# A change to a kernel

A Trainium2 kernel in raw Bass. Each change is traced through the code before it is run; then its result is given, and at the end why.

## The inputs

From the reference program:

~~~python
D_MODEL = 1024
BATCH = 1
SEQ = 512
DEPTH = 1
POOL_WINDOWS = (2, 4, 8, 16)
POOL_GROUPS = len(POOL_WINDOWS)
POOL_GROUP_DIM = D_MODEL // 16
POOL_WIDTH = POOL_GROUPS * POOL_GROUP_DIM
ATTN_PATTERNS = ((128, 1), (512, 4), (2048, 16))
N_ATTN_GROUPS = len(ATTN_PATTERNS)
HEAD_DIM = 64
HEADS_PER_GROUP = 4
N_ATTN_HEADS = N_ATTN_GROUPS * HEADS_PER_GROUP
ATTN_WIDTH = N_ATTN_HEADS * HEAD_DIM
ATTN_OUT_WIDTH = HEADS_PER_GROUP * HEAD_DIM
ROPE_THETA = 10000.0
BLOCK = 128
N_BRANCHES = 2
IN_WIDTH = POOL_WIDTH + 3 * ATTN_WIDTH + N_BRANCHES * D_MODEL
D_FF = ((8 * D_MODEL // 3 + 255) // 256) * 256
N_MOD = 9
EPS = 1e-6
DEPTH_2 = 2
N_MIXERS = 2
N_CONV_LAYERS = (DEPTH_2 + N_MIXERS - 1) // N_MIXERS
N_ATTN_LAYERS = DEPTH_2 // N_MIXERS
CONV_WIDTH = 3
N_HEADS = 16
KV_LATENT = 128
N_IDX_HEADS = 8
IDX_DIM = 64
TOPK_MAX = 256
Q_BLOCK = 128
ATTN_IN_WIDTH = N_HEADS * KV_LATENT + KV_LATENT + N_IDX_HEADS * IDX_DIM + IDX_DIM + N_IDX_HEADS
N_BUCKETS = 32
def setup_inputs(seed=0):
    out = dict(first_inputs(seed))
    for name, value in second_inputs(seed + 1).items():
        if name != "x":
            out[name + "_2"] = value
    return out
def setup_inputs(seed=0):
    import zlib
    import numpy as np
    out = dict(_drawn_inputs(seed))
    spreads = {}
    factors = {'g_norm_ffn1': 4.297,
     'g_norm_mix': 4.205,
     'pool_scale': 2.729,
     'g_norm_ffn2': 4.483,
     'kv_norm_g_2': 8.0,
     'kidx_ln_g_2': 8.0,
     'kidx_ln_b_2': 8.0,
     'router_bg_2': 6.78,
     'router_be_2': 8.0}
    for name, (base, spread) in spreads.items():
        noise = np.random.default_rng([zlib.crc32(name.encode()), seed]).standard_normal(out[name].shape)
        drawn = base * np.exp(spread * noise) if base else spread * noise
        out[name] = __import__('jax').numpy.asarray(drawn.astype(out[name].dtype))
    for name, factor in factors.items():
        out[name] = (out[name] * factor).astype(out[name].dtype)
    return out
~~~

## The kernel

This version passes the check below. Parts that the changes do not touch are left out, as marked.

~~~python
from contextlib import ExitStack
import numpy as np
import concourse.bass as bass
from concourse import mybir
F32 = mybir.dt.float32
I32 = mybir.dt.int32
U32 = mybir.dt.uint32
F32R = mybir.dt.float32r
ALU = mybir.AluOpType
ACT = mybir.ActivationFunctionType
AXX = mybir.AxisListType.X
P = 128
# ... lines 13 to 31 left out
HEADS2 = 16
# ... lines 33 to 51 left out
MIX = 22
# ... lines 53 to 102 left out
        self.eng, self.sem, self.n = eng, sem, 0
# ... lines 104 to 108 left out
def build(nc, A, out):
    with ExitStack() as ctx:
# ... lines 111 to 113 left out
        def sem(name):
            if name not in _sems:
                _sems[name] = ctx.enter_context(nc.semaphore(name))
            return _sems[name]
# ... lines 118 to 129 left out
        gates = sb("gates", [P, 24])
# ... lines 131 to 152 left out
        bank = [ctx.enter_context(nc.psum_tensor(f"bank{i}", [P, 512], F32)) for i in range(8)]
        ident = keep[:, CC["ident"]:CC["ident"] + P]
        causal = keep[:, CC["causal"]:CC["causal"] + P]
        before = keep[:, CC["before"]:CC["before"] + P]
# ... lines 157 to 175 left out
        spread = nc.dram_tensor("bias_spread", [P, HEADS2, 640], F32, kind="Internal").ap()
        scratch = nc.dram_tensor("bias_rows", [HEADS2, 640], F32, kind="Internal").ap()
# ... lines 178 to 183 left out
        UP = (rounded(12288, KT, SEQ), rounded(16384, KT, SEQ))
# ... lines 185 to 258 left out
        Q2 = area(0, HEADS2, SEQ)
        TOE = area(8192, HEADS2, SEQ)
# ... lines 261 to 277 left out
        def probs(u):
            qb, h = u // HEADS2, u % HEADS2
# ... lines 280 to 283 left out
        def out_slot(name, q):
            return 4 * ((q + (name == "dsa_out")) % 2)
# ... lines 286 to 296 left out
        OUT_BANK = {"ffn0_out": 0, "mix_out": 3, "ffn1_out": 10, "conv_out": 17, "dsa_out": 20}
# ... lines 298 to 361 left out
        for c, n in [(7, 4)] + [(c, 6 + 2 * c) for c in range(7)] + [(8, MIX), (9, MIX)]\
                + [(10 + g, MIX + 2 + 2 * g) for g in range(8)]:
# ... lines 364 to 377 left out
        latent_index = [(tall(A["attn_w_in"], HEADS2 * LATENT, LATENT), 0, LATENT),
                        (tall(A["attn_w_in"], HEADS2 * LATENT + LATENT + IDX_HEADS * IDX_DIM, 72), LATENT, LATENT + 72)]
        stream_b.append((latent_index, KT, LATENT + 72, "kv_mm", TT))
        for n in range(2):
            stream_b.append((tall(A["attn_w_in"], (HEADS2 + 1) * LATENT + 256 * n, 256), KT, 256, "qi_mm", 2 * n + 2))
        for c in range(8):
            stream_b.append((tall(A["attn_w_in"], 256 * c, 256), KT, 256, "dsa_q", 2 * c + 2))
        outs(stream_b, "dsa_out", A["attn_w_out"], HEADS2)
# ... lines 386 to 398 left out
        def slot_b(n):
            if n < 4:
                return 2 + n
            return 4 - 2 * (n % 2 == 0) if n < first["dsa_out"] else (n - first["dsa_out"]) % RING
# ... lines 403 to 405 left out
        for which in "ab":
            for n, slot in enumerate(slots[which]):
                if which == "a" and n == first["branch"]:
                    held[0], held[1], held[4], held[5] = [("mix_tile", MIX + v) for v in (14, 16, 16, 16)]
                if which == "b" and n == first["dsa_out"]:
# ... lines 411 to 416 left out
        splits, split_at = [], {}
        for name, which, ns in [
# ... lines 419 to 421 left out
                ("gates", "a", [mix_at[10 + g] for g in range(8)]),
# ... lines 423 to 429 left out
                ("dsa_out", "b", range(first["dsa_out"], first["dsa_out"] + 8))]:
# ... lines 431 to 433 left out
        for name, m in (("ffn0", KT), ("ffn0_out", 2 * FT), ("mix", KT), ("mix_out", KT), ("ffn1", 2 * KT), ("ffn1_out", 2 * FT),
                        ("conv", 2 * KT), ("conv_out", KT), ("dsa_q", TT),
                        ("dsa_out", 2 * HEADS2)):
            tiles_at[name] = n_
            n_ += m
        def high(i):
# ... lines 440 to 442 left out
            m, g = i - split_at["mix"], i - split_at["gates"]
# ... lines 444 to 453 left out
            if i >= split_at["dsa_out"]:
                buf = WHI[:, (i - split_at["dsa_out"]) % WBUF, 0:nk * cols]
# ... lines 456 to 460 left out
        def high_free(i):
            g = i - split_at["gates"]
            if 0 <= g < 3:
                return ("mix_tile", MIX) if g else None
# ... lines 465 to 488 left out
        OUTS = ("ffn0_out", "mix_out", "ffn1_out", "conv_out", "dsa_out")
# ... lines 490 to 496 left out
        def _(sp):
# ... lines 498 to 526 left out
            for layer in range(2):
                used = last_use["ab"[layer]]
                name = ("conv_out", "dsa_out")[layer]
# ... lines 530 to 537 left out
                sp.wait_ge(sem("t_low"), tiles_at[name] + (2 * HEADS2 if layer else KT))
# ... lines 539 to 587 left out
        def _(pool):
# ... lines 589 to 624 left out
            pool.wait_ge(sem("mix_evac"), 6)
# ... lines 626 to 645 left out
            for layer in range(2):
# ... lines 647 to 658 left out
                else:
# ... lines 660 to 665 left out
                    pool.dma_start(scratch, VB[0:HEADS2]).then_inc(sem("bias_dma"), 16)
# ... lines 667 to 669 left out
                    shifted = bass.AP(spread.tensor, P - 1, [[HEADS2 * 640 - 1, P], [640, HEADS2], [1, SEQ]])
# ... lines 671 to 673 left out
                    for i in range(HEADS2, 4 * HEADS2):
                        qb, h = i // HEADS2, i % HEADS2
                        n = (qb + 1) * P
                        if i >= HEADS2 + 3:
# ... lines 678 to 687 left out
                    for t in range(TT):
                        pool.tensor_tensor(HT[:, t], HT[:, t], ROW2, ALU.add).then_inc(sem("resid"), 1)
        @block.scalar
        def _(act):
# ... lines 692 to 703 left out
            def weights_high(i, j=None, more=0):
                which, n = splits[i]
                landed(act, which, n, more)
                if i >= WBUF and high_free(i):
                    s, v = high_free(i)
                    act.wait_ge(sem(s), v if j is None else j)
                buf, nk, cols = high(i)
                A_(buf, ring[:, slots[which][n], 0:nk * cols], ACT.Copy).then_inc(sem("w_high"), 1)
            def tile_high(dst, src):
                A_(dst, src, ACT.Copy).then_inc(sem("t_high"), 1)
            def out_high(name, kts, rhs, dst, ready, norm_no=None, staged=False):
                n = 2 * -(-kts // 4)
                for q in range(n):
                    if name == "mix_out" and q == 1:
                        pass
                    elif q or name == "mix_out":
                        weights_high(split_at[name] + q)
# ... lines 721 to 728 left out
                    if name == "mix_out" and q == 1:
                        weights_high(split_at[name] + q)
# ... lines 731 to 736 left out
            def norm(i, shift, split=False):
# ... lines 738 to 742 left out
                if i == 1:
                    weights_high(split_at["mix"])
                for k in range(KT):
                    act.wait_ge(sem("normed"), 8 * i + k + 1)
                    if split:
                        A_(UP[0][:, k], U[:, k], ACT.Identity, bias=shift(k)).then_inc(sem("t_high"), 1)
# ... lines 749 to 765 left out
            def first_norm():
# ... lines 767 to 775 left out
                def tile(k):
                    act.wait_ge(sem("normed"), k + 1)
                    A_(UP[0][:, k], U[:, k], ACT.Identity, bias=mod[:, k:k + 1]).then_inc(sem("t_high"), 1)
# ... lines 779 to 793 left out
            def ffn(i):
# ... lines 795 to 799 left out
                weights_high(s0 + 2)
                for j in range(2):
                    tile(j, j)
                weights_high(s0 + 3)
# ... lines 804 to 806 left out
                with act.Fori(0, 3) as it:
                    for r in range(3):
                        more = it * (16 if i else 32)
                        weights_high(s0 + 4 + 2 * r, it * 6 + (base + 2 * r + 2), more)
                        for s in range(2):
                            tile(it * 6 + (2 + 2 * r + s), s)
                        weights_high(s0 + 5 + 2 * r, it * 6 + (base + 2 * r + 4), more)
                weights_high(s0 + 22)
# ... lines 815 to 824 left out
                out_high(f"ffn{i}_out", FT, lambda k: G[:, k], UP, ready, 1 + 2 * i, True)
# ... lines 826 to 896 left out
            def moe(l):
# ... lines 898 to 904 left out
                def residual_back(t):
# ... lines 906 to 909 left out
                    x.then_inc(sem("resid"), 1)
# ... lines 911 to 922 left out
                    act.wait_ge(sem("turn_xtp"), i * 2 + 1)
                    for k in range(4):
                        x = A_(XW[:, k], bank[2][:, P * k:P * k + P], ACT.Identity, scale=gpart[:, l, k:k + 1],
                               bias=gpart[:, 2 + l, k:k + 1])
                    x.then_inc(sem("turn_xw"), 1)
                def spread_back(i):
                    act.wait_ge(sem("turn_oht"), i + 1)
                    A_(WL, bank[3][:, 0:1], ACT.Copy).then_inc(sem("turn_wl"), 1)
                    evac(OHT, bank[2][:], "turn_back")
                def gate_part(i, p):
                    act.wait_ge(sem("turn_ab"), i * 2 + (p + 1))
                    A_(SA[:, p], bank[p][:, 0:P], ACT.Silu).then_inc(sem("turn_silu"), 1)
                def turned(i):
                    for p in range(2):
                        act.wait_ge(sem("turn_tp"), i * 2 + (p + 1))
                        evac(HM[:, p], bank[p][:, 256:384], "turn_ht")
                def weighted(i):
                    act.wait_ge(sem("turn_wl"), i + 1)
                    for h in range(2):
                        act.wait_ge(sem("turn_y"), i * 2 + (h + 1))
                        A_(YH[:, h], bank[4 + h][:], ACT.Copy, scale=WL).then_inc(sem("turn_yh"), 1)
                def one_turn(i, more):
                    gate_part(i, 0)
                    spread_back(i)
                    gate_part(i, 1)
                    if more:
                        gathered(i + 1)
                    turned(i)
                    if more:
                        rows_low(i + 1)
                    weighted(i)
                i0 = first_turn(act, l)
                gathered(i0)
                rows_low(i0)
                one_turn(i0, True)
                act.wait_ge(sem("moe_plan"), l + 1)
                n = last_turn(act, l)
                with act.Fori(i0 + 1, n) as i:
                    one_turn(i, True)
                one_turn(n, False)
                return n
            first_norm()
            ffn(0)
            norm(1, lambda k: mod[:, 24 + k:25 + k])
            act.wait_ge(sem("angles"), 1)
            A_(sinT, TB[:, 0], ACT.Sin, scale=turn_sign).then_inc(sem("tables"), 1)
            A_(cosT, TB[:, 1], ACT.Sin).then_inc(sem("tables"), 1)
            weights_high(split_at["mix"] + 1)
            weights_high(split_at["mix"] + 2)
            def halves_swapped(r, src):
                if r >= 2:
                    act.wait_ge(sem("rope"), r - 1)
                for at in range(0, P, 32):
                    A_(bank[4 + r % 2][at:at + 32, :], src[at ^ 32:(at ^ 32) + 32, :], ACT.Copy)
            for m in range(MIX):
                act.wait_ge(sem("mix_tile"), m + 1)
                src = bank[m % 4][:]
                if 6 <= m < 18:
                    halves_swapped(m - 6, bank[m % 4])
                if m < 4:
                    evac(V[:, 0, m], src[:, 0:256], "mix_evac")
                elif m < 6:
                    evac(PB[:, m - 4, 16:528], src, "mix_evac")
                elif m < 12:
                    act.wait_ge(sem("tables"), 2)
                    evac(Q[:, m - 6], src, "mix_evac")
                elif m < 18:
                    evac(K[:, m - 12], src, "mix_evac")
                else:
                    evac(V[:, 1:3, m - 18], src.rearrange("p (g n) -> p g n", g=2), "mix_evac")
                if m % 2 and 5 <= m < 18:
                    weights_high(split_at["mix"] + (m + 1) // 2)
            weights_high(split_at["gates"] + 1)
            for k in range(2):
                act.wait_ge(sem("yp_mm"), k + 1)
                A_(YP[:, k], bank[6 + k][:], ACT.Copy, scale=col("pool_scale", k)).then_inc(sem("yp"), 1)
            def branch_gate(g):
                act.wait_ge(sem("mix_tile"), MIX + g + 1)
                A_(GT[:, g], bank[7][:], ACT.Sigmoid).then_inc(sem("mix_evac"), 1)
            def exponential(p):
                for s in range(2):
                    u = 2 * p + s
                    act.wait_ge(sem("att_max"), u + 1)
                    A_(S1[:, u % 4], S1[:, u % 4], ACT.Exp, bias=small[:, u:u + 1],
                       accum_out=small[:, 16 + u:17 + u]).then_inc(sem("att_e"), 1)
            def scaled(p):
                for s in range(2):
                    u = 2 * p + s
                    act.wait_ge(sem("att_ri"), u + 1)
                    A_(S1[:, u % 4], S1[:, u % 4], ACT.Copy, scale=small[:, 32 + u:33 + u]).then_inc(sem("att_p"), 1)
            def turned(p):
                act.wait_ge(sem("att_tp"), p + 1)
                act.wait_ge(sem("att_pv"), 2 * p)
# ... lines 1016 to 1023 stand in the diff
                branch_gate(2 * p - 1)
                scaled(p)
                turned(p - 1)
                if p < 7:
                    weights_high(split_at["gates"] + p + 1)
                branch_gate(2 * p)
            turned(7)
            branch_gate(15)
            out_high("mix_out", KT, lambda k: MG[:, k], UP_MIX, lambda k: act.wait_ge(sem("merged"), k + 1), 2)
            weights_high(split_at["ffn1"])
            weights_high(split_at["ffn1"] + 1)
            def square(i, th, d):
                act.wait_ge(sem("h"), half_count(i, d, th))
                C = half_tokens(th)
                A_(U[:, 4 + d, C], H[:, 4 + d, C], ACT.Square).then_inc(sem("squares"), 1)
            def root(i, th):
                act.wait_ge(sem("sumsq"), 2 * i - 2 + th)
                A_(small[:, 48 + 2 * th:50 + 2 * th], HALF_SUMS[th], ACT.Sqrt, scale=1.0 / D,
                   bias=epsc[:, 0:1]).then_inc(sem("root"), 1)
            def tile_half(i, th, n):
                k, C = TILES[i][n], half_tokens(th)
                act.wait_ge(sem("normed"), 16 * (i - 1) + 8 * th + n + 1)
                if i == 3 and th == 0 and n in (0, 2, 6):
                    act.wait_ge(sem("ffn1_out_used"), {0: 10, 2: 11, 6: 12}[n])
                shift = mod[:, 48 + k:49 + k] if i == 2 else epsc[:, 2:3]
                A_(UP[0][:, k, C], U[:, k, C], ACT.Identity, bias=shift).then_inc(sem("t_high"), 1)
            def norm_in_halves(i):
                A_(small[:, 56:57], epsc[:, 0:1], ACT.Sqrt)
                for d in range(4):
                    square(i, 0, d)
                if i == 2:
                    square(i, 1, 0)
                    root(i, 0)
                    square(i, 1, 1)
                    square(i, 1, 2)
                    tile_half(i, 0, 0)
                else:
                    root(i, 0)
                    tile_half(i, 0, 0)
                    for d in range(3):
                        square(i, 1, d)
                square(i, 1, 3)
                for n in range(1, 4):
                    tile_half(i, 0, n)
                root(i, 1)
                for n in range(4, KT):
                    tile_half(i, 0, n)
                for n in range(KT):
                    tile_half(i, 1, n)
            norm_in_halves(2)
            ffn(1)
            for i in range(2):
                weights_high(split_at["conv"] + i)
            norm_in_halves(3)
            weights_high(split_at["conv"] + 2)
            def conv_ready(k):
                act.wait_ge(sem("conv_bc"), k + 1)
                if k == 4:
                    act.wait_ge(sem("conv_b"), 8)
            def residual(g):
                act.wait_ge(sem("side_tp"), g + 2)
                evac(HT[:, g // 2, 512 * (g % 2):512 * (g % 2) + 512], bank[6 + g % 2][:], "side_out")
            for d in range(KT):
                act.wait_ge(sem("conv_c"), d + 1)
                if d >= 2:
                    act.wait_ge(sem("conv_u"), d - 1)
                evac(CG[:, d % 2], bank[3 * (d % 2)][:], "conv_cg")
                if d:
                    residual(d - 1)
# ... lines 1093 to 1095 left out
                if d % 2:
                    for i in range(3 if d < 7 else 1):
                        weights_high(split_at["conv"] + 3 * (d // 2 + 1) + i)
            residual(7)
            out_high("conv_out", KT, lambda k: BC[:, k], UP, lambda k: conv_ready(k), staged=True)
# ... lines 1101 to 1103 left out
            weights_high(split_at["dsa_qi"])
            weights_high(split_at["dsa_qi"] + 1)
            weights_high(split_at["dsa_q"])
            act.wait_ge(sem("var"), 1)
            A_(DS[:, 216:224], DS[:, 192:200], ACT.Sqrt).then_inc(sem("sdev"), 1)
            for t in range(4):
                act.wait_ge(sem("qi_mm"), t + 1)
                evac(QI[:, t], bank[t][:], "qi")
                if t == 1:
                    weights_high(split_at["dsa_q"] + 1)
            def query(h):
                act.wait_ge(sem("dsa_q"), h + 1)
                A_(Q2[:, h], query_bank(h)[:], ACT.Copy, scale=-LATENT ** -0.5).then_inc(sem("q2"), 1)
# ... lines 1117 to 1131 left out
            for h in range(2, HEADS2):
                if h % 2 == 0 and h < 14:
                    weights_high(split_at["dsa_q"] + h // 2 + 1)
                query(h)
            units = [(qb, h) for qb in range(TT) for h in range(HEADS2)]
            for i in range(len(units) + 3):
# ... lines 1138 to 1157 left out
                if i == 3 * HEADS2:
                    weights_high(split_at["dsa_out"])
            act.wait_ge(sem("att_tp"), ATT["tp"] + 64)
            out_high("dsa_out", HEADS2, lambda k: Q2[:, k], UP,
# ... lines 1162 to 1165 left out
        def _(dve):
# ... lines 1167 to 1206 left out
            def modulated_gates(i):
                a = 24 * i
                st.did(TSc(gates[:, 8 * i:8 * i + 8], mod[:, a + 16:a + 24], (0.5, 1.0, 0.5)[i], None, ALU.mult))
# ... lines 1210 to 1218 left out
            def out_low(name, kts, rhs, pair, first_half, presum=None, idle={}, half_at=None, staged=False):
                n = 2 * -(-kts // 4)
                m = tiles_at[name]
                for q in range(n):
                    if q in idle:
                        idle[q]()
                    by_halves = presum in (2, 3)
                    if q == (half_at or n // 2 + 1) and not by_halves:
                        first_half()
                    if q:
                        weights_low(split_at[name] + q)
                    if name != "mix_out" and (kts > KT or q < n // 2):
                        k0 = 4 * (q % (n // 2))
                        for k in range(k0, min(k0 + 4, kts)):
                            if q or not (staged or name == "dsa_out"):
                                tile_low(m, pair, out_slot(name, q) + k - k0, rhs(k))
                            m += 1
                    if by_halves and q == n // 2:
                        first_half()
                    if presum is not None and q == min(n // 2 + 2, n - 1):
                        dve.wait_ge(sem("squares"), H_AT[presum] + 4)
                        st.did(TTn(U[:, 0], U[:, 0], U[:, 1], ALU.add))
                        st.did(TTn(U[:, 2], U[:, 2], U[:, 3], ALU.add))
                        st.wait()
                        TTn(U[:, 0], U[:, 0], U[:, 2], ALU.add).then_inc(sem("presum"), 1)
# ... lines 1244 to 1248 left out
            def norm(i, gain, parts_of=None, shift=None):
                roots(i)
                dve.wait_ge(sem("rstd"), i + 1)
                def rest(k):
                    dve.wait_ge(sem("t_high"), tiles_at[parts_of] + k + 1)
                    high_part = UP[0][:, k].bitcast(F32)
                    if shift is None:
                        i = TTn(UP[1][:, k], U[:, k], high_part, ALU.subtract)
                    else:
                        i = STT(out=UP[1][:, k], in0=U[:, k], scalar=shift(k), in1=high_part,
# ... lines 1259 to 1267 left out
            def ffn(i):
# ... lines 1269 to 1327 left out
                out_low(f"ffn{i}_out", FT, lambda k: G[:, k], UP,
# ... lines 1329 to 1335 left out
            def gated_add(name, n, gate, half):
                for d in range(4):
                    k = 4 * half + d
                    bank_ready(name, n, half, d)
                    STT(out=H[:, k], in0=bank[k ^ out_first(name)][:], scalar=gates[:, gate + k:gate + k + 1], in1=H[:, k],
# ... lines 1341 to 1456 left out
            def rest_of(k):
                dve.wait_ge(sem("t_high"), tiles_at["ffn0"] + k + 1)
                STT(out=UP[1][:, k], in0=U[:, k], scalar=mod[:, k:k + 1], in1=UP[0][:, k].bitcast(F32),
# ... lines 1460 to 1504 left out
            for r in range(12):
# ... lines 1506 to 1508 left out
                dve.wait_ge(sem("mix_evac"), r + 7)
# ... lines 1510 to 1517 left out
            dve.wait_ge(sem("yp"), 2)
# ... lines 1519 to 1548 left out
            weights_low(split_at["gates"] + 1)
            for p in range(8):
# ... lines 1551 to 1554 left out
                if 1 <= p < 7:
                    weights_low(split_at["gates"] + p + 1)
            mixed(7)
            dve.wait_ge(sem("att_y"), 8)
            dve.wait_ge(sem("mix_evac"), MIX + 16)
# ... lines 1560 to 1573 left out
            out_low("mix_out", KT, lambda k: MG[:, k], UP_MIX, lambda: gated_add("mix_out", 2, 8, 0), 2)
            def gated_half(i, th, d):
# ... lines 1576 to 1581 left out
                STT(out=H[:, k, C], in0=bank[d + 4 * (1 - th)][:, 0:256], scalar=gates[:, gate + k:gate + k + 1], in1=H[:, k, C],
# ... lines 1583 to 1595 left out
            def rest_half(i, th, n):
                k, C = TILES[i][n], half_tokens(th)
                dve.wait_ge(sem("t_high"), tiles_at[{2: "ffn1", 3: "conv"}[i]] + 8 * th + n + 1)
                part = UP[0][:, k, C].bitcast(F32)
                if i == 2:
                    x = STT(out=UP[1][:, k, C], in0=U[:, k, C], scalar=mod[:, 48 + k:49 + k], in1=part,
                            op0=ALU.add, op1=ALU.subtract)
                else:
                    x = TTn(UP[1][:, k, C], U[:, k, C], part, ALU.subtract)
# ... lines 1605 to 1663 left out
            def deep_out(name, n, j, half, tiles=range(TT)):
                for t in tiles:
                    bank_ready(name, n, half, t)
                    deep_add(j, t, half, bank[4 * half + t][:])
            out_low("conv_out", KT, lambda k: BC[:, k], UP, lambda: None, staged=True)
            dve.wait_ge(sem("side_out"), 9)
            deep_out("conv_out", 2, 0, 0)
            layer_norm(0, lambda t: deep_out("conv_out", 2, 0, 1, (t,)))
            def moe(l):
# ... lines 1673 to 1806 left out
                def collect(i, start=False):
# ... lines 1808 to 1810 left out
                    for t in range(TT):
                        if start:
                            dve.wait_ge(sem("resid"), 8 * l + t + 1)
# ... lines 1814 to 1856 left out
            TSc(VB[0:HEADS2, 0:512], bank[2][0:HEADS2, :], -1.0, None, ALU.mult).then_inc(sem("vb"), 1)
            TSc(VB[0:HEADS2, 512:640], bank[3][0:HEADS2, 0:P], 0.0, -NEG, ALU.mult, ALU.add).then_inc(sem("vb"), 1)
# ... lines 1859 to 1899 left out
            st.wait()
            for t in range(TT):
                nc.vector.tensor_copy(KI[:, t, 0:64], KI[:, t, 64:128]).then_inc(sem("ki"), 1)
            weights_low(split_at["dsa_q"] + 1)
            m = 0
            for qb in range(1, TT):
                n = (qb + 1) * P
                acc = SM[:, qb - 1, 0:n]
                for h in range(IDX_HEADS):
                    dve.wait_ge(sem("idx_relu"), m + 1)
                    w = W8[:, qb, h:h + 1]
                    if h == 0:
                        TSc(acc, IR[:, m % 2, 0:n], w, None, ALU.mult).then_inc(sem("idx_acc"), 1)
                    else:
                        STT(out=acc, in0=IR[:, m % 2, 0:n], scalar=w, in1=acc, op0=ALU.mult, op1=ALU.add)\
                            .then_inc(sem("idx_acc"), 1)
                    m += 1
                    dve.wait_ge(sem("idx_acc"), m)
                st.did(TTn(acc[:, n - P:n], acc[:, n - P:n], causal, ALU.add))
            st.wait()
            for r in range(TOPK // 8):
                if r in (0, 4, 7, 9, 12, 14):
                    weights_low(split_at["dsa_q"] + 2 + (0, 4, 7, 9, 12, 14).index(r))
                for qb in range(1, TT):
                    acc = SM[:, qb - 1, 0:(qb + 1) * P]
                    st.did(nc.vector.max(DS[:, 224 + 8 * qb:232 + 8 * qb], acc))
                st.wait()
                for qb in range(1, TT):
                    acc = SM[:, qb - 1, 0:(qb + 1) * P]
                    st.did(nc.vector.match_replace(acc, DS[:, 224 + 8 * qb:232 + 8 * qb], acc, TAKEN))
                st.wait()
            for qb in range(1, TT):
                n = (qb + 1) * P
                TSc(MASK[:, qb - 1, 0:n], SM[:, qb - 1, 0:n], TAKEN / 2, -NEG, ALU.is_gt, ALU.mult)\
                    .then_inc(sem("mask"), 1)
            units = [(qb, h) for qb in range(TT) for h in range(HEADS2)]
            dve.wait_ge(sem("bias_dma"), 80)
            for i in range(len(units) + 8):
                if i < len(units):
                    qb, h = units[i]
                    n = (qb + 1) * P
                    S = S2[:, i % 4, 0:n]
                    dve.wait_ge(sem("att_mm"), ATT["mm"] + i + 1)
                    if i >= 4:
                        dve.wait_ge(sem("att_tp"), ATT["tp"] + i - 3)
                    added = TOE[:, h, SEQ - n:SEQ]
                    if qb:
                        dve.wait_ge(sem("masked"), i - HEADS2 + 1)
                        added = SM[:, i % 3, 0:n]
                    nc.vector.tensor_tensor_reduce(S, bank[i % 2][:, 0:n], added, 1.0, 3.0e38,
                                                   ALU.add, ALU.min, DS[:, i:i + 1]).then_inc(sem("att_max"), 1)
                if 0 <= i - 1 < len(units):
                    u = i - 1
                    dve.wait_ge(sem("att_e"), ATT["e"] + u + 1)
                    nc.vector.reciprocal(DS[:, 128 + u:129 + u], DS[:, 64 + u:65 + u]).then_inc(sem("att_ri"), 1)
                if i >= 3 and i % 2 == 0 and i - 3 < len(units):
                    u = i - 3
                    n = (units[u][0] + 1) * P
                    dve.wait_ge(sem("att_tp"), ATT["tp"] + u + 1)
                    if u >= 8:
                        dve.wait_ge(sem("att_pv"), ATT["pv"] + u // 4 - 1)
                    nc.vector.tensor_copy(probs(u), bank[3][:, 0:n].rearrange("p (j q) -> p j q", q=P))\
                        .then_inc(sem("turned_odd"), 1)
                for g in given_at(i - 1):
                    qb, h = units[4 * g]
                    dve.wait_ge(sem("att_pv"), ATT["pv"] + g + 1)
                    nc.vector.tensor_copy(Q2[:, h:h + 4, qb * P:qb * P + P],
                                          bank[4 + g % 2][:].rearrange("p (h q) -> p h q", h=4)).then_inc(sem("att_y"), 1)
                    if g == 14:
                        for k in range(4):
# ... lines 1970 to 1977 stand in the diff
        def _(pe):
            mm, tp = nc.tensor.matmul, nc.tensor.transpose
            pe.wait_ge(sem("pool_step"), 1)
            def ada_fold(a0, a1):
                pe.wait_ge(sem("ada_step"), steps_before(a1))
                for c in range(4):
                    x = mm(bank[3][32 * c:32 * c + 32, 0:2 * (a1 - a0)], fold,
                           BLOCKS[:, 2 * (a0 - ADA_FIRST):2 * (a1 - ADA_FIRST), c], start=True, stop=True)
                x.then_inc(sem("ada_mm"), a1 - a0)
            def ada_rows(a):
                landed(pe, "a", ada_first[a])
                if a >= 4:
                    pe.wait_ge(sem("ada_row"), a // 2 - 1)
                w = chunk("a", ada_first[a])
                for k in range(4):
                    x = mm(bank[4 + a // 2 % 2][32 * k:32 * k + 32, :], CZ[:, 4 * (a % 2) + k], w[:, k],
                           start=(a % 2 == 0), stop=(a % 2 == 1))
                x.then_inc(sem("ada_mm"), 1)
            def ada_sums(g):
                pe.wait_ge(sem("ada_row"), g + 1)
                if g:
                    pe.wait_ge(sem("ada_mod"), 2 * g)
                for q in range(4):
                    x = mm(bank[7][:, 4 * g + q:4 * g + q + 1], AROW[:, g % 2, P * q:P * q + P], ones[:, 0:1], start=True, stop=True)
                x.then_inc(sem("ada_sum"), 1)
            def sums(i, k, first_, ready, n):
                pe.wait_ge(sem(ready), n)
                for t in range(TT):
                    x = mm(norm_sums[:, t:t + 1], U[:, k, P * t:P * t + P], ones[:, 0:1],
                           start=(first_ and t == 0), stop=(k == KT - 1 and t == TT - 1))
                if k == KT - 1:
                    x.then_inc(sem("sumsq"), 1)
            def rstd(i):
                for t in range(TT):
                    pe.wait_ge(sem("diag"), TT * i + t + 1)
                    x = mm(bank[6][:, P * t:P * t + P], ones[:], diag[:, t], start=True, stop=True)
                x.then_inc(sem("rstd"), 1)
            def norm(i):
                for k in range(5, KT):
                    sums(i, k, k == 0, "squares", 8 * (i - 1) + k + 1)
                rstd(i)
            def half_sums(i, th, tiles):
                for k in tiles:
                    if k:
                        pe.wait_ge(sem("squares"), half_count(i, k - 4, th))
                    else:
                        pe.wait_ge(sem("presum"), i)
                    for t in range(2 * th, 2 * th + 2):
                        x = mm(HALF_SUMS[th][:, t - 2 * th:t - 2 * th + 1], U[:, k, P * t:P * t + P], ones[:, 0:1],
                               start=(k == 4 and t == 2 * th), stop=(k == KT - 1 and t == 2 * th + 1))
                if tiles[-1] == KT - 1:
                    x.then_inc(sem("sumsq"), 1)
            def half_rstd(i, th):
                for t in range(2 * th, 2 * th + 2):
                    pe.wait_ge(sem("diag"), TT * i + t + 1)
                    x = mm(HALF_RSTD[th][:, P * (t - 2 * th):P * (t - 2 * th) + P], ones[:], diag[:, t], start=True, stop=True)
                x.then_inc(sem("rstd"), 1)
            def pair_by_halves(i, parts_of, banks, chunks, ready):
                C = half_tokens(0)
                for which in range(2):
                    pe.wait_ge(sem("w_low"), chunks[which] + 1)
                for n, k in enumerate(TILES[i]):
                    pe.wait_ge(sem("t_low"), tiles_at[parts_of] + n + 1)
                    for s in range(2):
                        for which in range(2):
                            at = banks[s][which]
                            if n == 0:
                                pe.wait_ge(sem("h"), half_count(i, at, 1))
                            passes(bank[at][:, C], both(chunks[which]), (k, slice(P * s, P * s + P)),
                                   (UP[0][:, k, C], UP[1][:, k, C]), n == 0, n == KT - 1)
# ... lines 2048 to 2054 left out
                for s in range(2):
                    for n, k in enumerate(TILES[i]):
                        if s == 0:
                            pe.wait_ge(sem("t_low"), tiles_at[parts_of] + KT + n + 1)
                        for which in range(2):
                            x = passes(bank[banks[s][which]][:, C], both(chunks[which]), (k, slice(P * s, P * s + P)),
                                       (UP[0][:, k, C], UP[1][:, k, C]), n == 0, n == KT - 1)
# ... lines 2062 to 2085 left out
            def first_pair():
                def product(which, s, k):
                    return passes(bank[2 * s + which][:], both(which), (k, slice(P * s, P * s + P)),
                                  (UP[0][:, k], UP[1][:, k]), k == 0, k == KT - 1)
# ... lines 2090 to 2116 left out
            def ffn(i):
                a, b, g, base, s0 = sem("ffn_a"), sem("ffn_b"), sem("ffn_g"), FT * i, split_at[f"ffn{i}"]
                def pair(c, r, it):
                    for s in range(2):
# ... lines 2121 to 2124 left out
                        if it is None and r == s == 0:
                            for which, k in [(which, k) for k in range(KT) for which in range(2)]:
                                pe.wait_ge(sem("t_low"), tiles_at[f"ffn{i}"] + k + 1)
                                x = passes(bank[which][:], both(s0 + which), (k, slice(0, P)),
                                           (UP[0][:, k], UP[1][:, k]), k == 0, k == KT - 1)
                                if k == KT - 1:
                                    x.then_inc((a, b)[which], 1)
                        for which, sm in enumerate((a, b)) if it is not None or r + s else ():
# ... lines 2133 to 2135 left out
                            for k in range(KT):
                                x = passes(bank[2 * s + which][:], w, (k, slice(P * s, P * s + P)),
                                           (UP[0][:, k], UP[1][:, k]), k == 0, k == KT - 1)
# ... lines 2139 to 2147 left out
                outproj(f"ffn{i}_out", FT, UP, 1 + 2 * i)
# ... lines 2149 to 2300 left out
            landed(pe, "a", mix_at[7])
            w = chunk("a", mix_at[7])
            for k in range(KT):
                pe.wait_ge(sem("u"), k + 1)
                for t in range(TT):
                    x = mm(bank[t][:, 0:256], U[:, k, P * t:P * t + P], w[:, k, :], start=(k == 0), stop=(k == KT - 1))
                    if k == KT - 1:
                        x.then_inc(sem("mix_tile"), 1)
                if k < KT - 1:
                    x.then_inc(sem("v_mm"), 1)
            for m in range(4, MIX):
                pe.wait_ge(sem("mix_evac"), m - 3)
                if m < 18:
                    c, j = (m - 4) // 2, m % 2
                    pe.wait_ge(sem("w_low"), split_at["mix"] + c + 1)
                    for k in range(KT):
                        if m == 4:
                            pe.wait_ge(sem("t_low"), tiles_at["mix"] + k + 1)
                        x = passes(bank[m % 4][:], both(split_at["mix"] + c), (k, slice(P * j, P * j + P)),
                                   (UM[0][:, k], UM[1][:, k]), k == 0, k == KT - 1)
                else:
                    t = m - 18
                    pe.wait_ge(sem("w_low"), split_at["mix"] + 9)
                    lo = slots["a"][mix_at[8]]
                    for k in range(KT):
                        w = [v[:, at:at + 2, 256 * k:256 * k + 256] for v, at in ((WHM, 1), (ring_low, lo))]
                        for n, (a, b) in enumerate(((UM[0], w[0]), (UM[0], w[1]), (UM[1], w[0]))):
                            x = mm(bank[m % 4][:].rearrange("p (g n) -> p g n", g=2), a[:, k, t:SEQ:CLASSES], b,
                                   start=(k == n == 0), stop=(k == KT - 1 and n == 2))
                x.then_inc(sem("mix_tile"), 1)
            pe.wait_ge(sem("pool_d"), 1)
            pe.wait_ge(sem("wpool"), 64)
            for k in range(2):
                mm(bank[6 + k][:], wpool[:, k], PD[:, k], start=True, stop=True).then_inc(sem("yp_mm"), 1)
            def scores(p):
                hp, c = p // CLASSES, p % CLASSES
                pe.wait_ge(sem("att_s"), 2 * p)
                for g in range(3):
                    for s in range(2):
                        R = slice(64 * s, 64 * s + 64)
                        keys = K[R, hp, :] if g == 0 else K[R, 2 * g + hp, c:SEQ:CLASSES]
                        dst = bank[2 * s][:] if g == 0 else bank[2 * s + 1][:, P * (g - 1):P * g]
                        x = mm(dst, Q[R, 2 * g + hp, c:SEQ:CLASSES], keys, start=True, stop=True)
                        if g == 2:
                            x.then_inc(sem("att_mm"), 1)
            def branch_gate(g):
                i = split_at["gates"] + g // 2
                pe.wait_ge(sem("w_low"), i + 1)
                pe.wait_ge(sem("mix_evac"), MIX + g)
                for k in range(KT):
                    x = passes(bank[7][:], both(i), (k, slice(P * (g % 2), P * (g % 2) + P)),
                               (UM[0][:, k], UM[1][:, k]), k == 0, k == KT - 1)
                x.then_inc(sem("mix_tile"), 1)
            def turned(p):
                pe.wait_ge(sem("att_p"), 2 * p + 2)
                pe.wait_ge(sem("att_y"), p)
                for s in range(2):
                    for j in range(6):
                        dst = bank[4 + s][:, P * j:P * j + P] if j < 4 else bank[6][:, P * (2 * s + j - 4):P * (2 * s + j - 3)]
                        x = tp(dst, S1[:, 2 * (p % 2) + s, P * j:P * j + P], ident)
                x.then_inc(sem("att_tp"), 1)
            def values(p):
                hp, c = p // CLASSES, p % CLASSES
                pe.wait_ge(sem("att_pt"), p + 1)
                for j in range(6):
                    v = V[:, 0, j] if j < 4 else V[:, j - 3, c]
                    for s in range(2):
                        h = 2 * hp + s
                        x = mm(bank[4][64 * s:64 * s + 64, 0:P], v[:, 64 * h:64 * h + 64], PT1[:, s, P * j:P * j + P],
# ... lines 2370 to 2380 stand in the diff
                turned(p - 1)
                branch_gate(2 * p)
                values(p - 1)
            turned(7)
            branch_gate(15)
            values(7)
            n = first["branch"]
            landed(pe, "a", n)
            landed(pe, "a", n + 1)
            pe.wait_ge(sem("att_y"), 8)
            for d in range(KT):
                if d == 1:
                    pe.wait_ge(sem("mix_evac"), MIX + 16)
                if d >= 2:
                    pe.wait_ge(sem("merged"), d - 1)
                for b, y in enumerate((YP, YA)):
                    for k in range(2):
                        x = mm(bank[(2 * d + b) % 4][:], chunk("a", n + b)[:, k, P * d:P * d + P], y[:, k],
                               start=(k == 0), stop=(k == 1))
                x.then_inc(sem("merge_ab"), 1)
            outproj("mix_out", KT, UP_MIX, 2)
            ffn(1)
            def residual(g):
                pe.wait_ge(sem("normed"), 48)
                if g >= 2:
                    pe.wait_ge(sem("side_out"), g)
                for k in range(4):
                    x = tp(bank[6 + g % 2][:, P * k:P * k + P], U[:, 4 * (g % 2) + k, P * (g // 2):P * (g // 2) + P], ident)
                x.then_inc(sem("side_tp"), 1)
            names = ("conv_c", "conv_h", "conv_b")
            pair_by_halves(3, "conv", ((0, 1), (3, 2)), (split_at["conv"], split_at["conv"] + 1), names[:2])
            for j in range(4):
                for s in range(2):
                    d = 2 * j + s
                    if d >= 2:
                        pe.wait_ge(sem("conv_bc"), d - 1)
                    for which in range(3) if d >= 2 else (2,):
                        n = split_at["conv"] + 3 * j + which
                        pe.wait_ge(sem("w_low"), n + 1)
                        w = both(n)
                        for k in range(KT):
                            if d == 2 and which == 2 and k == 0:
                                pe.wait_ge(sem("conv_u"), 2)
                            x = passes(conv_bank(d, which)[:], w, (k, slice(P * s, P * s + P)),
                                       (UP[0][:, k], UP[1][:, k]), k == 0, k == KT - 1)
                        x.then_inc(sem(names[which]), 1)
                    residual(d)
            pe.wait_ge(sem("conv_bc"), 7)
            pe.wait_ge(sem("conv_cg"), 8)
            pe.wait_ge(sem("rows"), 16 * 12)
            token_output("conv_out", KT, UP, lambda t: turn_tokens(0, t), lambda t: logits_of(0, t))
            def moe(l):
                def residual_back(t):
                    for h in range(2):
                        for k in range(4):
                            x = tp(bank[RESID_BANKS[t][h]][:, P * k:P * k + P], U[:, 4 * h + k, P * t:P * t + P], ident)
                    x.then_inc(sem("resid_tp"), 1)
                residual_back(0)
                residual_back(1)
                pe.wait_ge(sem("moe_ge"), 8 * l + 3)
                counts = bank[5][:, 0:320].rearrange("p (t n) -> p t n", n=EXPERTS)
                mm(counts, ONES, NUMBER.unsqueeze(1).broadcast_to([P, 5, EXPERTS]), start=True, stop=False)
                pe.wait_ge(sem("moe_ea"), l + 1)
                mm(counts[:, 0:4], BEFORE, EA, start=False, stop=False)
                for j in range(TT):
                    x = mm(counts[:, 1:5], ONES, EAZ[:, 3 - j:7 - j], start=False, stop=(j == 3))
                x.then_inc(sem("moe_rank"), 1)
                residual_back(2)
                pe.wait_ge(sem("resid"), 8 * l + 1)
# ... lines 2450 to 2547 left out
                pe.wait_ge(sem("resid"), 8 * l + 2)
                gather(i0, True)
                rows(i0)
                pe.wait_ge(sem("resid"), 8 * l + 4)
# ... lines 2552 to 2586 left out
                if l == 0:
# ... lines 2588 to 2592 left out
                    mm(bank[2][0:HEADS2, :], RB[0:BUCKETS], BKT[0:BUCKETS, 0:512], start=True, stop=True)
                    mm(bank[3][0:HEADS2, 0:P], RB[0:BUCKETS], BKT[0:BUCKETS, 512:640], start=True, stop=True)\
# ... lines 2595 to 2661 left out
            for h in range(2, HEADS2):
# ... lines 2663 to 2670 left out
            units = [(qb, h) for qb in range(TT) for h in range(HEADS2)]
            def logits(u):
# ... lines 2673 to 2676 left out
                mm(bank[u % 2][:, 0:n], Q2[:, h, qb * P:qb * P + P], CKVT[:, 0:n], start=True, stop=True)\
# ... lines 2678 to 2708 left out
            token_output("dsa_out", HEADS2, UP, lambda t: turn_tokens(2, t), lambda t: logits_of(1, t))
# ... lines 2710 to 2740 left out
~~~

## The check

Each version is built for the chip and then run in the instruction-level simulator with its race detector on. The run must end, and the outputs must be finite and agree with the reference within bounds. A version can fail by a data race, a semaphore race, a deadlock, NaN or inf, wrong values, a read of memory that it has not written, or a refusal by the build. The simulator fills memory that was never written with NaN and refuses most reads of bytes that still belong to an earlier tile.

## Change 1, to the kernel above

~~~diff
--- before.py
+++ after.py
@@ -1016,8 +1016,8 @@
                 for s in range(2):
                     st.did(A_(PT1[:, s, 0:512], bank[4 + s][:], ACT.Copy))
                 A_(PT1[:, :, 512:768], bank[6][:].rearrange("p (s n) -> p s n", s=2), ACT.Copy).then_inc(sem("att_pt"), 1)
+            branch_gate(0)
             exponential(0)
-            branch_gate(0)
             scaled(0)
             for p in range(1, 8):
                 exponential(p)
@@ -1970,8 +1970,10 @@
                             tile_low(tiles_at["dsa_out"] + k, UP, out_slot("dsa_out", 0) + k, Q2[:, k])
                 if i == 3 * HEADS2 + 2:
                     weights_low(split_at["dsa_out"])
-            dve.wait_ge(sem("resid"), 8)
-            out_low("dsa_out", HEADS2, lambda k: Q2[:, k], UP, lambda: deep_out("dsa_out", 4, 2, 0), half_at=6)
+            def first_dsa_half():
+                dve.wait_ge(sem("resid"), 8)
+                deep_out("dsa_out", 4, 2, 0)
+            out_low("dsa_out", HEADS2, lambda k: Q2[:, k], UP, first_dsa_half, half_at=6)
             layer_norm(2, lambda t: deep_out("dsa_out", 4, 2, 1, (t,)))
             moe(1)
         @block.tensor
@@ -2370,11 +2372,10 @@
                                start=(j == 0), stop=(j == 5))
                         if j == 5:
                             x.then_inc(sem("att_pv"), 1)
-            pe.wait_ge(sem("mix_evac"), MIX)
+            branch_gate(0)
             pe.wait_ge(sem("rope"), 12)
             pe.wait_ge(sem("yp"), 2)
             scores(0)
-            branch_gate(0)
             for p in range(1, 8):
                 scores(p)
                 branch_gate(2 * p - 1)
~~~

### Trace

1. Hunks in order.
 - ACT: `branch_gate(0)` now precedes `exponential(0)`. It touches bank 7, GT[:, 0], `mix_tile` and `mix_evac`.
 - DVE: `dve.wait_ge(sem("resid"), 8)` moves from before `out_low("dsa_out", ...)` into the callback `first_dsa_half`. It touches HT and banks 0 to 3.
 - PE: `branch_gate(0)` moves ahead of the waits on `rope` 12 and `yp` 2 and ahead of `scores(0)`, and the explicit `mix_evac` wait on MIX is removed. It touches bank 7 and banks 0 to 3.

2. Does the removed `mix_evac` wait leave `scores(0)` open? Before its matmuls `branch_gate(0)` has `pe.wait_ge(sem("mix_evac"), MIX + g)`, which is 22 for g = 0, the removed value. It runs before `scores(0)`, so Q, K, V and banks 0 to 3 keep their order. `rope` 12 still precedes `scores(0)`, which covers the rotated Q and K.

3. Could the new ACT order deadlock? ACT waits for `mix_tile` 23. PE reaches that increment after `w_low` split_at["gates"]+1 and `mix_evac` 22. ACT issues weights_high for index split_at["mix"] + 9 at m = 17. The tile list has seven chunks plus chunks 8 and 9 before the gates, so that index is split_at["gates"]. The high half is therefore made before ACT's gate, and `mix_evac` reaches 22 at m = 21. Then `scores(0)` releases `att_mm` without needing ACT's gate. ACT's `exponential(0)` waits for `att_max`, two increments later on the same chain. No printed cycle appears.

4. Do the counts on `mix_evac` stay distinct? Gate 0 on ACT makes it 23, and PE's gate 1 waits for MIX + 1 = 23. ACT is the incrementer in every printed case, and its gates remain 0, 1, 2 and so on up to 15. The middle gate 7 waits for 29 and the last, 15, for 37. `mix_tile` likewise goes 23 up to 38.

5. Who last used bank 7 before gate 0? PE issues `mm(bank[6 + k][:], wpool[:, k], PD[:, k], ...)`, so k = 1 fills bank 7 and `yp_mm` becomes 2. ACT then waits for `yp_mm` 2 and runs `A_(YP[:, k], bank[6 + k][:], ACT.Copy, ...)`, reading bank 7 and making `yp` 2. In the old order, `pe.wait_ge(sem("yp"), 2)` stood between that read and gate 0's `passes(bank[7][:], ...)`. In the new order it follows those matmuls.

6. Does another wait close that gap? `mix_evac` 22 comes from ACT's m = 21 evacuation, which ACT issues before weights_high(split_at["gates"] + 1) and before both YP copies. It can be met while bank 7 is unread. PE writes bank 7 by the k = 1 pool product and goes straight to gate 0, whose first matmul overwrites the same columns ACT has just been released to read.

7. The remaining candidate is `w_low` split_at["gates"]+1. It signals the low half of gate chunk 0, made by DVE. DVE has `dve.wait_ge(sem("yp"), 2)` after its twelve-trip rope loop, and the call for gate chunk 0 is not printed; only calls for later gate chunks, from `weights_low(split_at["gates"] + 1)` on, stand later. If the hidden call came after that `yp` wait, `w_low` would order the pair. ACT makes the matching high half at m = 17, which is trip r = 11 of DVE's loop (`mix_evac` r + 7 = 18), so a companion call inside that loop is the natural place, but the lines are left out. The explicit PE wait on `yp` also had little use for `scores(0)`, which writes only banks 0 to 3. Its printed role was bank 7.

8. What would the overlap do? By the Trainium skill's PSUM page, a TensorE write and a ScalarE read of one bank and quadrant at once is a collision, and the hardware does not arbitrate. All four quadrants of bank 7 are involved. A write by PE before ACT's read also destroys the pool product.

9. DSA hunk: n = 2 * 4 = 8 and half_at = 6. `by_halves` is false as `presum` is None, so the callback fires at q = 6, before any `deep_add` of this output. `resid` 8 covers the four pool additions `HT[:, t] + ROW2`, so HT is ordered. Trips q = 1 to 5 issue weights_low, and trips 1 to 3 write low tiles in UP. Whether ROW2 shares those bytes is not printed. Low tiles for q = 0 were already written before the old wait. The later `layer_norm` follows the callback.

10. Weighing: the DSA hunk and the ACT move look ordered. The PE move takes the only printed edge from ACT's YP read of bank 7 to gate 0's write. Only the hidden position of one `weights_low` could restore it, and the pairing in step 7 points to its being earlier. The forecast is an unordered pair on bank 7, reported by the race detector before any comparison of values.

Verdict before the run: it fails with a data race (chance of passing: 13 in 100).

### Result

The version failed with a data race.

~~~text
PsumBankConflict: PSUM bank conflict (core 0): Activation READ(bank7) and the earlier PE WRITE(bank7) both use PSUM bank 7, partitions 0-31, and nothing orders them: the earlier instruction is PE instruction #2171 and engine Activation is only synchronized with PE instructions through #2163.
Prior Instruction I-8639 :  PE Matmult out=[dt.float32@bank7_set:[[512, 128], [1, 512]]] in=[dt.float32r@picked_set+1024:[[4096, 128], [1, 512]], dt.float32r@parts_set+21088:[[28544, 128], [1, 128]]] start_tensor_calc=False stop_tensor_calc=False tile_size=(128, 128) tile_position=(0, 0) 
Current Instruction I-1407 : ACT Activation wait:S[yp_mm]>=2 out=[dt.float32@arena_set+27744:[[28544, 128], [1, 512]]] in=[dt.float32@bank7_set:[[512, 128], [1, 512]], 0, dt.float32@par_set+113:[[202, 128], [1, 1]], 0] func=ActivationFunctionType.Copy  update:S[yp]++1
~~~

## Trying a fix

Steps 5 and 6 found this fault. Activation I-1407, waiting on `yp_mm` 2, is the YP copy from `bank7`; PE write I-8639, #2171, is gate 0, beyond the synchronized #2163. The repair must put the `yp` 2 wait before gate 0 while keeping gate 0 before `scores(0)`.

~~~diff
--- before.py
+++ after.py
@@ -2373,7 +2373,7 @@
                         if j == 5:
                             x.then_inc(sem("att_pv"), 1)
-            branch_gate(0)
             pe.wait_ge(sem("rope"), 12)
             pe.wait_ge(sem("yp"), 2)
+            branch_gate(0)
             scores(0)
             for p in range(1, 8):
~~~

Both YP copies finish before `yp` 2, so gate 0 can no longer overwrite unread bank 7. Keeping the gate after `rope` 12 also puts ACT's earlier GT[:, 0] write behind the rotation. The waits do not depend on gate 0, so no printed cycle appears. Remaining risks are an unprinted overlap of GT with data DVE still uses before `att_max`, and of the early dsa_out low tiles with ROW2 before `resid` 8. Chance of passing: 77 in 100.

The patched version passed the check.

The run confirms that the bank 7 conflict is gone and no hidden fault showed; the patched version was not run on a chip. The patch cures the fault; gate 0 also waits for `rope` 12, which guards no access to bank 7. Whether `yp` 2 could be met before `rope` 12, and whether GT needs the `rope` wait, rest on left-out lines. The gate stays before `scores(0)` and the DSA change is kept. The GT overlap was a guess at left-out lines. No hunk was tested alone.

## Why change 1 failed

The deciding rule, from the Trainium skill's PSUM page and enforced by the check, is that two engines on one bank and quadrant must be ordered. Before the change, `pe.wait_ge(sem("yp"), 2)` stood ahead of gate 0, and `yp` counts ACT's finished reads. A chip would be harmed: that page has the collision unarbitrated with wrong reads, and by the code an earlier gate write destroys the pool product even without overlap (not run).

The trace in hindsight. The forecast was right, by the real cause. Steps 5 and 6 decided it.

Step 9 is false in "Trips 1 to 3 write low tiles in UP". With kts = 16 above KT = 8, `kts > KT or q < n // 2` holds on every trip, so trips 1 to 7 write them, and 1 to 5 come before the callback.

Step 7 rested on a left-out `weights_low` call. The failing run settles it: no such wait ordered the pair. Step 9 left ROW2's bytes open; the patched version keeps the DSA change and passed, so the simulator accepts it.

To carry over. When a matmul group is hoisted above waits on the same queue, find for its PSUM bank the last accesses by other engines, reads and writes, and check that a wait still ahead of the group counts each of them or an event ordered after it, rather than only an earlier event of that engine.
